# A change to a kernel

A Trainium2 kernel in Tile for eight cores. Each change is traced through the code before it is run; then its result is given, and at the end why.

## The inputs

From the reference program:

~~~python
D_MODEL = 1024
BATCH = 1
SEQ = 256
DEPTH = 1
CHUNK = 64
Q_BLOCK = 128
MIX_WIDTH = D_MODEL
FOX_HEAD_DIM = 64
FOX_WIDTH = MIX_WIDTH // 2
FOX_HEADS = FOX_WIDTH // FOX_HEAD_DIM
GLA_HEADS = 4
GLA_VAL_WIDTH = MIX_WIDTH - FOX_WIDTH
GLA_VAL_DIM = GLA_VAL_WIDTH // GLA_HEADS
GLA_KEY_WIDTH = GLA_VAL_WIDTH // 2
GLA_KEY_DIM = GLA_KEY_WIDTH // GLA_HEADS
GLA_GATE_RANK = 16
GLA_GATE_TAU = 16.0
N_EXPERTS = 32
TOP_K = 4
D_FF = D_MODEL
SWIGLU_LIMIT = 7.0
SWIGLU_ALPHA = 1.702
EPS = 1e-5
PROJ_SPLITS = (FOX_WIDTH, FOX_WIDTH, FOX_WIDTH, FOX_HEADS,
               GLA_KEY_WIDTH, GLA_KEY_WIDTH, GLA_VAL_WIDTH, GLA_GATE_RANK, GLA_VAL_WIDTH)
PROJ_WIDTH = sum(PROJ_SPLITS)
kernel_name = "hybrid_fox_gla_moe_block"
_drawn_inputs = setup_float32
def setup_float32(seed: int = 0) -> dict:
    key = jax.random.key(0)
    ks = jax.random.split(key, 20)
    f32 = jnp.float32
    nrm = lambda k, shape, s: jax.random.normal(k, shape, f32) * s
    return {
        "x": jax.random.normal(ks[0], (BATCH, SEQ, D_MODEL), f32),
        "norm1_g": 1.0 + nrm(ks[1], (DEPTH, D_MODEL), 0.02),
        "w_in": nrm(ks[2], (DEPTH, D_MODEL, PROJ_WIDTH), D_MODEL ** -0.5),
        "fox_f_bias": jnp.linspace(1.0, 5.0, FOX_HEADS, dtype=f32)[None] + nrm(ks[3], (DEPTH, FOX_HEADS), 0.1),
        "gla_gate_up": nrm(ks[4], (DEPTH, GLA_GATE_RANK, GLA_KEY_WIDTH), GLA_GATE_RANK ** -0.5),
        "gla_gate_bias": nrm(ks[5], (DEPTH, GLA_KEY_WIDTH), 0.1),
        "gla_norm_g": 1.0 + nrm(ks[6], (DEPTH, GLA_VAL_DIM), 0.02),
        "w_out": nrm(ks[7], (DEPTH, MIX_WIDTH, D_MODEL), MIX_WIDTH ** -0.5),
        "norm2_g": 1.0 + nrm(ks[8], (DEPTH, D_MODEL), 0.02),
        "router_w": nrm(ks[9], (DEPTH, D_MODEL, N_EXPERTS), D_MODEL ** -0.5),
        "router_b": nrm(ks[10], (DEPTH, N_EXPERTS), 0.01),
        "exp_w_in": nrm(ks[11], (DEPTH, N_EXPERTS, D_MODEL, 2 * D_FF), D_MODEL ** -0.5),
        "exp_b_in": nrm(ks[12], (DEPTH, N_EXPERTS, 2 * D_FF), 0.02),
        "exp_w_out": nrm(ks[13], (DEPTH, N_EXPERTS, D_FF, D_MODEL), D_FF ** -0.5),
        "exp_b_out": nrm(ks[14], (DEPTH, N_EXPERTS, D_MODEL), 0.02),
        "final_g": 1.0 + nrm(ks[15], (D_MODEL,), 0.02),
    }
def setup_float32(seed=0):
    import zlib
    import numpy as np
    out = dict(_drawn_inputs(seed))
    spreads = {}
    factors = {'exp_b_in': 5.509, 'exp_b_out': 6.386, 'final_g': 2.861}
    for name, (base, spread) in spreads.items():
        noise = np.random.default_rng([zlib.crc32(name.encode()), seed]).standard_normal(out[name].shape)
        drawn = base * np.exp(spread * noise) if base else spread * noise
        out[name] = __import__('jax').numpy.asarray(drawn.astype(out[name].dtype))
    for name, factor in factors.items():
        out[name] = (out[name] * factor).astype(out[name].dtype)
    return out
def setup_inputs():
    return {k: jnp.asarray(v).astype(jnp.bfloat16) for k, v in setup_float32(0).items()}
~~~

## The kernel

This version passes the check below.

~~~python
from contextlib import ExitStack
import concourse.bass as bass
from concourse import mybir
ALL = ("core_a", "core_b", "hbm")
BF = mybir.dt.bfloat16
F32 = mybir.dt.float32
HF = mybir.dt.float16
OP = mybir.AluOpType
AF = mybir.ActivationFunctionType
AX = mybir.AxisListType
RG = [list(range(8))]
EPS = 1e-5
CAP = 64
NEG = -1.0e30
DEPTH = 4
A2A = "R (S p) (g f) -> S (p g) R f"
AGP = "R (p g) f -> S (R p) (g f)"
PG = dict(p=16, g=8)
def input_shard_spec():
    return {
        "w_in": (None, ALL, None),
        "exp_w_in": (None, ALL, None, None),
        "exp_b_in": (None, ALL, None),
        "exp_w_out": (None, ALL, None, None),
        "exp_b_out": (None, ALL, None),
    }
def kernel(tc, ins, outs):
    nc = tc.nc
    V, A, G, PE, SP = nc.vector, nc.scalar, nc.gpsimd, nc.tensor, nc.sync
    ds = bass.ds
    out = outs[0]
    x = ins["x"]
    psp = SP.partition_id()
    pac = A.partition_id()
    pgp = G.partition_id()
    pdv = V.partition_id()
    def after(inst, prev, sync=False):
        cls = mybir.DependencyClass.Sync if sync else mybir.DependencyClass.NoSync
        tc.add_manual_dep(inst.ins, prev.ins.name,
                          mybir.DependencyInfo(cls, mybir.DependencyReason.DATA), reason="order")
    class Chain:
        def __init__(self):
            self.prev = None
        def __call__(self, inst):
            if self.prev is not None:
                after(inst, self.prev)
            self.prev = inst
            return inst
    peq, acq, dvq = Chain(), Chain(), Chain()
    with ExitStack() as stack:
        wp = stack.enter_context(tc.sbuf_pool(name="wring", bufs=1))
        sb = stack.enter_context(tc.sbuf_pool(name="keep", bufs=1))
        pp = stack.enter_context(tc.psum_pool(name="ps", bufs=8))
        mstack = ExitStack()
        mx = mstack.enter_context(tc.sbuf_pool(name="mix", bufs=1))
        def bank(dt=F32):
            return pp.tile([128, 512] if dt == F32 else [128, 1024], dt, tag="b", name="b")
        A.preload_act_table_set("natural_log_exp_and_others")
        wrow = mx.tile([128, 3096], BF, name="wrow")
        wdup = mx.tile([128, 8, 210], BF, name="wdup")
        W1 = mx.tile([128, 8, 192], BF, name="W1")
        W2 = mx.tile([128, 8, 128], BF, name="W2")
        W3 = mx.tile([128, 8, 210], BF, name="W3")
        X = [mx.tile([128, 1024], BF, name=f"X{a}") for a in range(2)]
        wi_ = ins["w_in"][0]
        SP.dma_start(out=wrow[:, 1536:3096], in_=wi_[:, 1536:3096])
        A.dma_start(out=wrow[:, 0:1536], in_=wi_[:, 0:1536])
        SP.dma_start(out=X[0][:], in_=x[0, 0:128, :])
        A.dma_start(out=X[1][:], in_=x[0, 128:256, :])
        d4 = wdup[:].rearrange("p (h t) f -> p h t f", t=2)
        def four(off):
            return wrow[:, off:off + 256].rearrange("p (h f) -> p h f", h=4).unsqueeze(2).to_broadcast([128, 4, 2, 64])
        V.tensor_copy(d4[:, :, :, 0:64], four(1544))
        V.tensor_copy(d4[:, :, :, 80:144], four(1800))
        rws = mx.tile([128, 32], BF, name="rws")
        rw = sb.tile([128, 8, 32], BF, name="rw")
        rwv = ins["router_w"][0].rearrange("(c g f) e -> c f g e", c=2, f=64)
        for c in range(2):
            A.dma_start(out=rws[c * 64:(c + 1) * 64, :].unsqueeze(1), in_=rwv[c, :, ds(pac, 1), :])
        gvs = wrow[:, 2056:2568].rearrange("p (h t f) -> p h t f", h=4, t=2)
        A.copy(d4[:, :, 0, 144:208], gvs[:, :, 1, :])
        A.copy(d4[:, :, 1, 144:208], gvs[:, :, 0, :])
        V.tensor_copy(wdup[:, :, 64:80], wrow[:, 2568:2584].unsqueeze(1).to_broadcast([128, 8, 16]))
        V.tensor_copy(wdup[:, :, 208:209], wrow[:, 1536:1544].unsqueeze(2))
        V.memset(wdup[:, :, 209:210], 0.0)
        with tc.collective(replica_groups=RG, shared_outs=[W1[:], W2[:], W3[:], rw[:]], sems=4) as cc:
            s1 = wrow[:, 0:1536].rearrange("p (s c) -> p s c", s=3)
            got = [cc.remote_dma_broadcast_einops(W1[:].rearrange("p r (s f) -> p r s f", s=3), s1, remote_sem=cc.sems[0],
                                                  rearrange="R p s (S f) -> S p R s f")]
            n3 = cc.remote_dma_broadcast_einops(W3[:], wdup[:].rearrange("p s f -> p (s f)"), remote_sem=cc.sems[2],
                                                rearrange="R p (S f) -> S p R f")
            n2 = 0
            for i, off in enumerate((2056, 2584)):
                n2 += cc.remote_dma_broadcast_einops(W2[:, :, i * 64:(i + 1) * 64], wrow[:, off:off + 512], remote_sem=cc.sems[1],
                                                     rearrange="R p (S f) -> S p R f")
            got += [n2, n3, cc.remote_dma_broadcast_einops(rw[:], rws[:], remote_sem=cc.sems[3], repeat="R p e -> S p R e")]
            for t, n, sm_ in zip((W1, W2, W3, rw), got, cc.sems):
                cc.wait_inc(sm_, n, acquire=[t[:]])
        wor = mx.tile([128, 1024], BF, name="wor")
        SP.dma_start(out=wor[0:64, :], in_=ins["w_out"][0, ds(psp * 64, 64), :])
        SP.dma_start(out=wor[64:128, :], in_=ins["w_out"][0, ds(psp * 64 + 512, 64), :])
        ident = sb.tile([128, 128], BF, name="ident")
        identf = sb.tile([128, 128], F32, name="identf")
        identh = sb.tile([128, 128], HF, name="identh")
        onesb = sb.tile([128, 128], BF, name="onesb")
        V.memset(onesb[:], 1.0)
        epst = sb.tile([128, 1], F32, name="epst")
        V.memset(epst[:], EPS)
        def sel(outap, inap, op, base, pattern, cm, fill=0.0):
            G.affine_select(out=outap, in_=inap, compare_op=op, fill=fill, base=base,
                            pattern=pattern, channel_multiplier=cm)
        sel(ident[:], onesb[:], OP.is_equal, 0, [[-1, 128]], 1)
        g1r = mx.tile([8, 128], BF, name="g1r")
        G.dma_start(out=g1r[:], in_=ins["norm1_g"][0].rearrange("(k p) -> k p", p=128))
        row = mx.tile([1, 65], BF, name="row")
        G.dma_start(out=row[:, 0:64], in_=ins["gla_norm_g"][0:1, ds((pgp % 2) * 64, 64)])
        G.dma_start(out=row[:, 64:65], in_=ins["fox_f_bias"][0:1, ds(pgp, 1)])
        gg = sb.tile([8, 2, 2, 64], BF, name="gg")
        for i, nm_ in enumerate((ins["norm2_g"][0], ins["final_g"])):
            G.dma_start(out=gg[:, i, :, :], in_=nm_.rearrange("(c g f) -> g c f", c=2, f=64))
        up = mx.tile([32, 64], BF, name="up")
        G.dma_start(out=up[0:16, :], in_=ins["gla_gate_up"][0, :, ds((pgp // 2) * 64, 64)])
        G.dma_start(out=up[16:17, :], in_=ins["gla_gate_bias"][0:1, ds((pgp // 2) * 64, 64)])
        V.tensor_copy(identh[:], ident[:])
        V.tensor_copy(identf[:], ident[:])
        nuinc = mx.tile([128, 256], BF, name="nuinc")
        V.memset(nuinc[:], -1.0)
        sel(nuinc[:, 0:128], nuinc[:, 0:128], OP.is_ge, 0, [[1, 128]], -1)
        m1 = mx.tile([128, 128], BF, name="m1")
        sel(m1[:], onesb[:], OP.is_gt, 0, [[-1, 128]], 1)
        m0 = mx.tile([128, 128], BF, name="m0")
        h0 = mx.tile([128, 128], BF, name="h0")
        V.memset(m0[64:128, :], 0.0)
        V.memset(h0[64:128, :], 0.0)
        V.memset(h0[0:64, :], 1.0)
        V.tensor_copy(m0[0:64, :], m1[0:64, :])
        negm = mx.tile([128, 128], BF, name="negm")
        V.memset(negm[:], 0.0)
        sel(negm[:], negm[:], OP.is_ge, 0, [[-1, 128]], 1, fill=NEG)
        glT = mx.tile([32, 256], HF, name="glT")
        V.memset(glT[:], 1.0)
        ustr = sb.tile([128, 128], BF, name="ustr")
        sel(ustr[:], onesb[:], OP.is_gt, 0, [[1, 128]], -1)
        iot = sb.tile([128, CAP], F32, name="iot")
        G.iota(iot[:], pattern=[[1, CAP]], base=1, channel_multiplier=0, allow_small_or_imprecise_dtypes=True)
        blk = sb.tile([128, 128], F32, name="blk")
        V.memset(blk[:], 1.0)
        bv = blk[:].rearrange("q (p g) -> q p g", g=8)
        sel(bv, bv, OP.is_ge, 0, [[-8, 16], [0, 8]], 1)
        sel(bv, bv, OP.is_ge, 7, [[8, 16], [0, 8]], -1)
        selb = sb.tile([128, 4, CAP], BF, name="selb")
        V.memset(selb[:], 1.0)
        sel(selb[:], selb[:], OP.is_equal, 0, [[-1, 4], [0, CAP]], 1)
        bi = sb.tile([128, 2048], BF, name="bi")
        V.memset(bi[:], 0.0)
        bo = sb.tile([128, 1024], BF, name="bo")
        V.memset(bo[:], 0.0)
        cT = sb.tile([128, 2, 128], HF, name="cT")
        V.memset(cT[:], 0.0)
        xo = sb.tile([128, 2, 2, 64], BF, name="xo")
        xov = x[0].rearrange("(a q) (c g f) -> a c q g f", a=2, c=2, f=64)
        for a in range(2):
            for c in range(2):
                G.dma_start(out=xo[:, a, c, :], in_=xov[a, c, ds(pgp * 16, 16), :, :])
        rb = sb.tile([32, 32], BF, name="rb")
        G.dma_start(out=rb[:], in_=ins["router_b"][0:1, :].to_broadcast([32, 32]))
        G.dma_start(out=bi[0:4, :], in_=ins["exp_b_in"][0])
        G.dma_start(out=bo[0:4, :], in_=ins["exp_b_out"][0])
        ss = mx.tile([128, 2], F32, name="ss")
        sq = mx.tile([128, 1024], BF, name="sq")
        r1 = mx.tile([128, 2], F32, name="r1")
        xn = [mx.tile([128, 1024], HF, name=f"xn{a}") for a in range(2)]
        g1p = bank(BF)
        PE.transpose(g1p[:, 0:8], g1r[:], ident[0:8, 0:8])
        g1T = mx.tile([128, 8], F32, name="g1T")
        V.tensor_copy(g1T[:], g1p[:, 0:8])
        xT = mx.tile([128, 8, 256], HF, name="xT")
        for a in range(2):
            A.activation(sq[:], X[a][:], AF.Square, accum_out=ss[:, a:a + 1])
            A.activation(r1[:, a:a + 1], ss[:, a:a + 1], AF.Ln, scale=1.0 / 1024, bias=epst[:, 0:1])
            A.activation(r1[:, a:a + 1], r1[:, a:a + 1], AF.Exp, scale=-0.5)
            V.tensor_scalar(xn[a][:], X[a][:], r1[:, a:a + 1], None, OP.mult)
            tp = bank(HF)
            for k in range(8):
                PE.transpose(tp[:, k * 128:(k + 1) * 128], xn[a][:, k * 128:(k + 1) * 128], identh[:])
            if a == 0:
                V.tensor_tensor(xT[:, :, 0:128], tp[:].rearrange("p (k t) -> p k t", k=8),
                                g1T[:].unsqueeze(2).to_broadcast([128, 8, 128]), OP.mult)
            else:
                for k in range(8):
                    A.activation(xT[:, k, 128:256], tp[:, k * 128:(k + 1) * 128], AF.Copy, scale=g1T[:, k:k + 1])
        pgt = bank()
        for k in range(8):
            PE.matmul(pgt[0:80, 0:256], W3[:, k, 0:80], xT[:, k, :], start=(k == 0), stop=(k == 7))
        gqT = mx.tile([64, 256], HF, name="gqT")
        V.tensor_copy(glT[0:16, :], pgt[64:80, 0:256])
        A.activation(gqT[:], pgt[0:64, 0:256], AF.Copy, scale=0.125)
        vv = mx.tile([128, 2, 64], HF, name="vv")
        gk = mx.tile([128, 2, 64], F32, name="gk")
        gv = mx.tile([128, 2, 128], HF, name="gv")
        go = mx.tile([128, 2, 64], F32, name="go")
        Z = mx.tile([128, 2, 65], F32, name="Z")
        prow = bank()
        PE.matmul(prow[:, 0:65], onesb[0:1, :], row[:], start=True, stop=True)
        ngf = mx.tile([128, 65], F32, name="ngf")
        V.tensor_copy(ngf[:], prow[:, 0:65])
        ng, fbf = ngf[:, 0:64], ngf[:, 64:65]
        pz = bank()
        for a in range(2):
            PE.matmul(pz[:, a * 64:(a + 1) * 64], glT[0:17, a * 128:(a + 1) * 128], up[0:17, :], start=True, stop=True)
        V.tensor_copy(Z[:, :, 0:64], pz[:, 0:128].rearrange("p (a c) -> p a c", a=2))
        pns = []
        for a in range(2):
            pn = bank()
            for k in range(8):
                xk = xT[:, k, a * 128:(a + 1) * 128]
                PE.matmul(pn[:, 0:129], xk, W3[:, k, 80:209], start=(k == 0), stop=False, skip_group_check=True)
                PE.matmul(pn[:, 129:193], xk, W1[:, k, 128:192], start=False, stop=False, skip_group_check=True)
                PE.matmul(pn[:, 193:321], xk, W2[:, k, :], start=False, stop=(k == 7), skip_group_check=True)
            V.tensor_scalar(Z[:, a, 64:65], pn[:, 128:129], fbf, None, OP.add)
            pns.append(pn)
        az = mx.tile([128, 2, 65], F32, name="az")
        ls = mx.tile([128, 2, 65], HF, name="ls")
        V.scalar_tensor_tensor(az[:], Z[:], -1.0, Z[:], OP.mult, OP.max)
        A.activation(az[:], az[:], AF.Exp, scale=-1.0)
        A.activation(az[:], az[:], AF.Ln, bias=1.0)
        V.scalar_tensor_tensor(ls[:], Z[:], 0.0, az[:], OP.min, OP.subtract)
        for a in range(2):
            pn = pns[a]
            V.tensor_copy(gk[:, a, :], pn[:, 0:64])
            V.tensor_copy(go[:, a, :], pn[:, 257:321])
            A.copy(gv[:, a, 0:64], pn[:, 193:257])
            A.copy(gv[:, a, 64:128], pn[:, 64:128])
            A.copy(vv[:, a, :], pn[:, 129:193])
        pqk = bank()
        for k in range(8):
            PE.matmul(pqk[:, 0:256], W1[:, k, 0:128], xT[:, k, :], start=(k == 0), stop=(k == 7))
        qT = mx.tile([64, 256], HF, name="qT")
        kT = mx.tile([64, 256], HF, name="kT")
        A.activation(qT[:], pqk[0:64, 0:256], AF.Copy, scale=0.125)
        V.tensor_copy(kT[:], pqk[64:128, 0:256])
        pk = bank()
        pkv = pk[:, 0:384].rearrange("p (i c) -> p i c", i=6)
        PE.matmul(pkv[:, 0:3, :], m1[:], ls[:, 0:1, 0:64].to_broadcast([128, 3, 64]), start=True, stop=False, skip_group_check=True)
        PE.matmul(pkv[:, 4, :], m1[:], ls[:, 1, 0:64], start=False, stop=False, skip_group_check=True)
        PE.matmul(pkv[:, 3:6:2, :], m0[:], ls[:, :, 0:64], start=False, stop=False, skip_group_check=True)
        PE.matmul(pkv[:, 1, :], h0[:], ls[:, 1, 0:64], start=False, stop=False, skip_group_check=True)
        PE.matmul(pkv[:, 2, :], onesb[:], ls[:, 1, 0:64], start=False, stop=True, skip_group_check=True)
        ek = mx.tile([128, 6, 64], F32, name="ek")
        A.activation(ek[:], pkv, AF.Exp, scale=1.0 / 16)
        kd = mx.tile([128, 6, 64], HF, name="kd")
        V.tensor_tensor(kd[:, 0:4, :], ek[:, 0:4, :], gk[:, 0:1, :].to_broadcast([128, 4, 64]), OP.mult)
        V.tensor_tensor(kd[:, 4:6, :], ek[:, 4:6, :], gk[:, 1:2, :].to_broadcast([128, 2, 64]), OP.mult)
        pr_ = mx.tile([128, 2, 256], F32, name="pr_")
        pb = mx.tile([128, 2, 256], HF, name="pb")
        sm = mx.tile([128, 2], F32, name="sm")
        nm = mx.tile([128, 2], F32, name="nm")
        sc = []
        for a in range(2):
            n = 128 * (a + 1)
            s_ = bank()
            PE.matmul(s_[:, 0:n], ls[:, 0, 64:65].to_broadcast([128, 128]), nuinc[:, 0:n], start=True, stop=False, skip_group_check=True)
            if a == 1:
                PE.matmul(s_[:, 128:256], ls[:, 1, 64:65].to_broadcast([128, 128]), nuinc[:, 0:128], start=False, stop=False, skip_group_check=True)
            PE.matmul(s_[:, a * 128:n], ident[:], negm[:], start=False, stop=False, skip_group_check=True)
            sc.append(s_)
        for a in range(2):
            n = 128 * (a + 1)
            s_ = sc[a]
            PE.matmul(s_[:, 0:n], qT[:, a * 128:(a + 1) * 128], kT[:, 0:n], start=False, stop=True, skip_group_check=True)
            V.tensor_reduce(nm[:, a:a + 1], s_[:, 0:n], AX.X, OP.max, negate=True)
            A.activation(pr_[:, a, 0:n], s_[:, 0:n], AF.Exp, bias=nm[:, a:a + 1], accum_out=sm[:, a:a + 1])
            V.reciprocal(sm[:, a:a + 1], sm[:, a:a + 1])
            V.tensor_scalar(pb[:, a, 0:n], pr_[:, a, 0:n], sm[:, a:a + 1], None, OP.mult)
        pst = bank()
        psv = pst[0:64, :].rearrange("p (j v) -> p j v", j=4)
        PE.matmul(psv[:, 1, :], kd[:, 0, :], gv[:, 0, :], start=True, stop=False, skip_group_check=True)
        PE.matmul(psv[:, 2, :], kd[:, 1, :], gv[:, 0, :], start=False, stop=False, skip_group_check=True)
        PE.matmul(psv[:, 3, :], kd[:, 2, :], gv[:, 0, :], start=False, stop=False, skip_group_check=True)
        PE.matmul(psv[:, 3, :], kd[:, 4, :], gv[:, 1, :], start=False, stop=False, skip_group_check=True)
        PE.matmul(psv[:, 0, :], kd[0:64, 3, :], gv[0:64, 0, :], start=False, stop=False, skip_group_check=True)
        PE.matmul(psv[:, 2, :], kd[0:64, 5, :], gv[0:64, 1, :], start=False, stop=True, skip_group_check=True)
        stb = mx.tile([64, 4, 128], HF, name="stb")
        V.tensor_copy(stb[:, 0:2, :], psv[:, 0:2, :])
        A.copy(stb[:, 2:4, :], psv[:, 2:4, :])
        po = bank()
        for j in range(4):
            a, h = j // 2, j % 2
            PE.matmul(po[h * 64:h * 64 + 64, a * 128:(a + 1) * 128], gqT[:, j * 64:(j + 1) * 64], stb[:, j, :],
                      start=True, stop=True)
        eg = mx.tile([128, 2, 64], F32, name="eg")
        G.tensor_scalar(eg[:], go[:], -80.0, None, OP.max)
        A.activation(eg[:], eg[:], AF.Exp, scale=-1.0)
        G.tensor_scalar(eg[:], eg[:], 1.0, None, OP.add)
        V.reciprocal(eg[:], eg[:])
        G.tensor_tensor(eg[:], eg[:], go[:], OP.mult)
        G.tensor_tensor(eg[:], eg[:], ng[:].unsqueeze(1).to_broadcast([128, 2, 64]), OP.mult)
        ptp = bank(HF)
        PE.transpose(ptp[:, 0:128], pb[:, 0, 0:128], identh[:])
        PE.transpose(ptp[:, 128:256], pb[:, 1, 0:128], identh[:])
        PE.transpose(ptp[:, 256:384], pb[:, 1, 128:256], identh[:])
        pT = mx.tile([128, 384], HF, name="pT")
        V.tensor_copy(pT[:], ptp[:, 0:384])
        feat = mx.tile([128, 256], HF, name="feat")
        pf = bank()
        PE.matmul(pf[0:64, 0:256], vv[:, 0, :], pT[:, 0:256], start=True, stop=False, skip_group_check=True)
        PE.matmul(pf[0:64, 128:256], vv[:, 1, :], pT[:, 256:384], start=False, stop=True, skip_group_check=True)
        A.copy(feat[0:64, :], pf[0:64, 0:256])
        so = mx.tile([128, 2], F32, name="so")
        for a in range(2):
            A.activation(sq[:, 0:128], po[:, a * 128:(a + 1) * 128], AF.Square, accum_out=so[:, a:a + 1])
        A.activation(so[:], so[:], AF.Ln, scale=1.0 / 128, bias=epst[:, 0:1])
        A.activation(so[:], so[:], AF.Exp, scale=-0.5)
        gl = mx.tile([128, 2, 64], HF, name="gl")
        ptg = bank(HF)
        for a in range(2):
            V.scalar_tensor_tensor(gl[:, a, :], po[:, a * 128:a * 128 + 64], so[:, a:a + 1], eg[:, a, :], OP.mult, OP.mult)
            PE.transpose(ptg[0:64, a * 128:(a + 1) * 128], gl[:, a, :], identh[:])
        V.tensor_copy(feat[64:128, :], ptg[0:64, 0:256])
        s8 = mx.tile([8, 16, 8], BF, name="s8")
        V.tensor_copy(s8[:], ident[0:8, 0:8].unsqueeze(1).to_broadcast([8, 16, 8]))
        pgg = bank()
        PE.matmul(pgg[:, 0:256], s8[:].rearrange("i p g -> i (p g)"), gg[:].rearrange("g i c f -> g (i c f)"), start=True, stop=True)
        ggt = sb.tile([128, 2, 2, 64], BF, name="ggt")
        V.tensor_copy(ggt[:], pgg[:, 0:256].rearrange("p (i c f) -> p i c f", i=2, c=2))
        g2t, gft = ggt[:, 0, :, :], ggt[:, 1, :, :]
        part = [sb.tile([128, 2, 512], HF, name=f"part{c}", tag=f"part{c}") for c in range(2)]
        recv = [sb.tile([128, 8, 2, 64], HF, name=f"recv{c}") for c in range(2)]
        with tc.collective(replica_groups=RG, shared_outs=[recv[0][:], recv[1][:]], sems=2) as cc:
            inc = [0, 0]
            for c in range(2):
                for a in range(2):
                    pw = bank()
                    PE.matmul(pw[:], feat[:, a * 128:(a + 1) * 128], wor[:, c * 512:(c + 1) * 512], start=True, stop=True)
                    V.tensor_copy(part[c][:, a, 0:256], pw[:, 0:256])
                    A.copy(part[c][:, a, 256:512], pw[:, 256:512])
                    inc[c] += cc.remote_dma_broadcast_einops(recv[c][:, :, a, :], part[c][:, a, :], remote_sem=cc.sems[c],
                                                             rearrange=A2A, sizes=PG)
            for c in range(2):
                cc.wait_inc(cc.sems[c], inc[c], acquire=[recv[c][:]])
        mstack.close()
        eb = stack.enter_context(tc.sbuf_pool(name="exp", bufs=1, reuse_waits="tile"))
        sq2 = eb.tile([128, 128], BF, name="sq2")
        hh = sb.tile([128, 2, 2, 64], F32, name="hh")
        s2 = sb.tile([128, 2], F32, name="s2")
        r2 = sb.tile([128, 2], F32, name="r2")
        n2f = sb.tile([128, 2, 2, 64], F32, name="n2f")
        n2b = sb.tile([128, 2, 2, 64], HF, name="n2b")
        N2 = [sb.tile([128, 1024], HF, name=f"N2_{a}") for a in range(2)]
        cmb = sb.tile([32, 32], F32, name="cmb")
        N2c = sb.tile([128, 2, 32], F32, name="N2c")
        nTh = sb.tile([128, 2, 128], HF, name="nTh")
        nTl = sb.tile([128, 2, 128], HF, name="nTl")
        def sum8(rc, dst, add):
            ph = bank()
            for r in range(8):
                PE.matmul(ph[:, 0:128], ident[:], rc[:, r, :, :], start=(r == 0), stop=(r == 7))
            V.tensor_tensor(dst, ph[:, 0:128].rearrange("p (a f) -> p a f", a=2), add, OP.add)
        with tc.collective(replica_groups=RG, shared_outs=[N2[0][:], N2[1][:], N2c[:]], sems=2) as cc:
            for c in range(2):
                sum8(recv[c], hh[:, :, c, :], xo[:, :, c, :])
            for a in range(2):
                A.activation(sq2[:], hh[:, a, :, :], AF.Square, accum_out=s2[:, a:a + 1])
            pb_ = bank()
            PE.matmul(pb_[:, 0:2], blk[:], s2[:], start=True, stop=True)
            A.activation(r2[:], pb_[:, 0:2], AF.Ln, scale=1.0 / 1024, bias=epst[:, 0:1])
            A.activation(r2[:], r2[:], AF.Exp, scale=-0.5)
            inc1 = 0
            pnt = bank()
            for a in range(2):
                V.scalar_tensor_tensor(n2f[:, a, :, :], hh[:, a, :, :], r2[:, a:a + 1], g2t, OP.mult, OP.mult)
                A.copy(n2b[:, a, :, :], n2f[:, a, :, :])
                for c in range(2):
                    inc1 += cc.remote_dma_broadcast_einops(N2[a][:, c * 512:(c + 1) * 512], n2b[:, a, c, :], remote_sem=cc.sems[0],
                                                           repeat=AGP, sizes=PG)
                PE.transpose(pnt[:, a * 128:(a + 1) * 128], n2f[:, a, :, :].rearrange("p c f -> p (c f)"), identf[:])
            pntv = pnt[:, 0:256].rearrange("p (a q) -> p a q", a=2)
            V.tensor_copy(nTh[:], pntv)
            V.tensor_tensor(nTl[:], pntv, nTh[:], OP.subtract)
            plg = bank()
            i = 0
            for t in (nTh, nTl):
                for g in range(8):
                    lv = t[:].rearrange("f a (p g) -> f g a p", g=8)[:, g, :, :]
                    PE.matmul(plg[0:32, 0:32], lv, rw[:, g, :], start=(i == 0), stop=(i == 15))
                    i += 1
            lg = sb.tile([32, 32], F32, name="lg")
            V.tensor_tensor(lg[:], plg[0:32, 0:32], rb[:], OP.add)
            m8 = sb.tile([32, 8], F32, name="m8")
            V.max(m8[:], lg[:])
            nmx = sb.tile([32, 1], F32, name="nmx")
            V.tensor_scalar(nmx[:], m8[:, 0:1], -1.0, None, OP.mult)
            ex = sb.tile([32, 32], F32, name="ex")
            lastexp = A.activation(ex[:], lg[:], AF.Exp, bias=nmx[:, 0:1])
            gs = sb.tile([32, 1], F32, name="gs")
            exm = sb.tile([32, 32], F32, name="exm")
            V.scalar_tensor_tensor(exm[:], lg[:], m8[:, 3:4], ex[:], OP.is_ge, OP.mult, accum_out=gs[:, 0:1])
            V.reciprocal(gs[:], gs[:])
            V.tensor_scalar(cmb[:], exm[:], gs[:, 0:1], None, OP.mult)
            inc2 = cc.remote_dma_broadcast_einops(N2c[:], cmb[:], remote_sem=cc.sems[1], repeat="R (a p) e -> S (R p) a e",
                                                  sizes=dict(p=16, a=2))
            cc.wait_inc(cc.sems[0], inc1, acquire=[N2[0][:], N2[1][:]])
            cc.wait_inc(cc.sems[1], inc2, acquire=[N2c[:]])
        silu_set = A.preload_act_table(AF.Silu)
        after(silu_set, lastexp)
        chunks = {}
        order = []
        for pr in range(2):
            for e in (2 * pr, 2 * pr + 1):
                order += [("i", e, k, 0) for k in range(8)]
            for q in range(4):
                order += [("o", pr, h, q) for h in range(2)]
        prev = []
        def issue(dst, src, free=False):
            d = SP.dma_start(out=dst, in_=src)
            if len(prev) >= DEPTH and not free:
                after(d, prev[-DEPTH], sync=True)
            prev.append(d)
            return d
        for key in order:
            kind, e, k, c = key
            t = wp.tile([128, 2048], BF, tag="w", name="w", bufs=29)
            if kind == "i":
                for hf in range(2):
                    issue(t[:, hf * 1024:(hf + 1) * 1024], ins["exp_w_in"][0, e, k * 128:(k + 1) * 128, hf * 1024:(hf + 1) * 1024])
            else:
                tv = t[:].rearrange("p (e j f) -> p e j f", e=2, j=4)
                nj = 2 if key == order[-1] else 4
                for j0 in range(0, 4, nj):
                    for i in range(2):
                        r0 = k * 512 + j0 * 128
                        src = ins["exp_w_out"][0, 2 * e + i, r0:r0 + nj * 128, c * 256:(c + 1) * 256].rearrange("(j p) f -> p j f", p=128)
                        d = issue(tv[:, i, j0:j0 + nj, :], src, free=(nj == 2 and i + j0 > 0))
                        if i == 0 and j0 == 0 and key == order[-2]:
                            gate = d
            chunks[key] = t
        cl = eb.tile([128, 2, 4], F32, name="cl")
        mk = eb.tile([128, 2, 4], HF, name="mk")
        nsel = N2c[:, :, ds(pdv * 4, 4)]
        V.tensor_scalar(mk[:], nsel, 0.0, None, OP.is_gt)
        V.tensor_copy(cl[:], nsel)
        ppos = bank()
        PE.matmul(ppos[:, 0:8], ustr[:], mk[:].rearrange("p a e -> p (a e)"), start=True, stop=False, skip_group_check=True)
        PE.matmul(ppos[:, 4:8], onesb[:], mk[:, 0, :], start=False, stop=True, skip_group_check=True)
        pos = eb.tile([128, 2, 4], F32, name="pos")
        V.scalar_tensor_tensor(pos[:], ppos[:, 0:8].rearrange("p (a e) -> p a e", a=2), 1.0, mk[:], OP.add, OP.mult)
        ovm = eb.tile([128, 8], HF, name="ovm")
        V.tensor_scalar(ovm[:], pos[:].rearrange("p a e -> p (a e)"), float(CAP), None, OP.is_gt)
        pov = bank()
        PE.matmul(pov[:, 0:8], onesb[:], ovm[:], start=True, stop=True)
        ovs = eb.tile([1, 1], F32, name="ovs")
        V.tensor_reduce(ovs[:], pov[0:1, 0:8], AX.X, OP.max)
        extra = eb.tile([128, 2, 1024], HF, name="extra")
        ovi = eb.tile([1, 1], mybir.dt.int32, name="ovi")
        V.tensor_scalar(ovi[:], ovs[:], 0.0, None, OP.is_gt)
        P = eb.tile([128, 2, 4, CAP], HF, name="P")
        Pg = eb.tile([128, 2, 4, CAP], HF, name="Pg")
        for a in range(2):
            V.tensor_tensor(P[:, a, :, :], iot[:].unsqueeze(1).to_broadcast([128, 4, CAP]),
                            pos[:, a, :].unsqueeze(2).to_broadcast([128, 4, CAP]), OP.is_equal)
        xg = eb.tile([128, 8, 4 * CAP], HF, name="xg")
        for kk in range(4):
            px = bank()
            for k2 in range(2):
                k = kk * 2 + k2
                for a in range(2):
                    PE.matmul(px[:, k2 * 256:(k2 + 1) * 256], N2[a][:, k * 128:(k + 1) * 128],
                              P[:, a, :, :].rearrange("p e s -> p (e s)"), start=(a == 0), stop=(a == 1))
            (V.tensor_copy if kk % 2 == 0 else A.copy)(xg[:, 2 * kk:2 * kk + 2, :], px[:].rearrange("p (k s) -> p k s", k=2))
        clb = eb.tile([128, 2, 4], HF, name="clb")
        PgT = eb.tile([128, 2, 256], HF, name="PgT")
        ysb = [[eb.tile([128, 256], HF, name=f"ysb{pr}{q}") for q in range(4)] for pr in range(2)]
        def gates():
            V.tensor_copy(clb[:], cl[:])
            for a in range(2):
                pgi = G.tensor_tensor(Pg[:, a, :, :], P[:, a, :, :], cl[:, a, :].unsqueeze(2).to_broadcast([128, 4, CAP]), OP.mult)
            after(G.memset(extra[:], 0.0), pgi)
            ptt = bank(HF)
            for pr in range(2):
                for a in range(2):
                    PE.transpose(ptt[:, pr * 256 + a * 128:pr * 256 + a * 128 + 128],
                                 Pg[:, a, 2 * pr:2 * pr + 2, :].rearrange("p e s -> p (e s)"), identh[:])
            V.tensor_copy(PgT[:], ptt[:, 0:512].rearrange("p (r t) -> p r t", r=2))
            pct = bank(HF)
            for a in range(2):
                PE.transpose(pct[0:4, a * 128:(a + 1) * 128], clb[:, a, :], identh[:])
            V.tensor_copy(cT[0:4, :, :], pct[0:4, 0:256].rearrange("p (a t) -> p a t", a=2))
        part2 = [[sb.tile([128, 512], HF, name=f"pt2{c}{a}") for a in range(2)] for c in range(2)]
        recv2 = [[sb.tile([128, 8, 64], HF, name=f"rc2{c}{a}") for a in range(2)] for c in range(2)]
        h2 = eb.tile([128, 2, 64], F32, name="h2")
        sq3 = eb.tile([128, 64], F32, name="sq3")
        hg = eb.tile([128, 2, 2, 64], F32, name="hg")
        s3 = eb.tile([128, 2, 2], F32, name="s3")
        r3 = eb.tile([128, 2], F32, name="r3")
        ob = [eb.tile([128, 2, 64], BF, name=f"ob{a}") for a in range(2)]
        def warm(t, n):
            for _ in range(n):
                peq(PE.matmul(t[:], ident[:], bo[:, 0:512], start=True, stop=True))
        def warm64(t, n):
            for _ in range(n):
                peq(PE.matmul(t[0:64, 0:256], ident[:, 0:64], bo[:, 0:256], start=True, stop=True))
        def gemm1(e, each=None):
            pg, pl = bank(), bank()
            def dst(m):
                return (pg if m < 8 else pl)[:, (m % 8) * 64:(m % 8) * 64 + 64]
            for m in range(16):
                peq(PE.matmul(dst(m), bi[:, m * 128:(m + 1) * 128], selb[:, e, :], start=(m % 8 == 0), stop=False, skip_group_check=True))
            for k in range(8):
                w = chunks[("i", e, k, 0)]
                for m in range(16):
                    peq(PE.matmul(dst(m), w[:, m * 128:(m + 1) * 128], xg[:, k, e * CAP:(e + 1) * CAP],
                                  start=False, stop=(k == 7), skip_group_check=True))
                if each is not None:
                    each(k)
            gm = eb.tile([128, 512], F32, name="gm", bufs=2)
            lm = eb.tile([128, 512], F32, name="lm", bufs=2)
            uu = eb.tile([128, 512], F32, name="uu", bufs=2)
            ac = eb.tile([128, 512], HF, name="ac", bufs=2)
            V.tensor_scalar(gm[:], pg[:], 7.0, None, OP.min)
            si = A.activation(uu[:], gm[:], AF.Silu, scale=1.702)
            V.tensor_scalar(lm[:], pl[:], 7.0, -7.0, OP.min, OP.max)
            V.scalar_tensor_tensor(ac[:], lm[:], 1.0, uu[:], OP.add, OP.mult)
            return ac, si
        def gemm2(pr, q, h, py, acts):
            w = chunks[("o", pr, h, q)][:].rearrange("p (e j f) -> p e j f", e=2, j=4)
            for jj in range(4):
                j = h * 4 + jj
                for i in range(2):
                    peq(PE.matmul(py[i * 64:i * 64 + 64, 0:256], acts[i][:, j * 64:(j + 1) * 64], w[:, i, jj, :],
                                  start=(j == 0), stop=(j == 7)))
        def overflow():
            gx = eb.tile([128, 2, 4], F32, name="gx")
            acf = eb.tile([128, 256], HF, name="acf")
            xTf = [sb.tile([128, 4, 256], HF, name=f"xTf{i}", tag=f"part{i}") for i in range(2)]
            actT = [sb.tile([128, 2, 256], HF, name=f"actT{i}", tag=f"fin{i // 2}{i % 2}") for i in range(4)]
            V.scalar_tensor_tensor(gx[:], pos[:], float(CAP), cl[:], OP.is_gt, OP.mult)
            for kk in range(4):
                px = bank()
                for k2 in range(2):
                    for a in range(2):
                        k = kk * 2 + k2
                        PE.matmul(px[:, k2 * 256 + a * 128:k2 * 256 + a * 128 + 128], N2[a][:, k * 128:(k + 1) * 128], identh[:], start=True, stop=True)
                V.tensor_copy(xTf[kk // 2][:, (kk % 2) * 2:(kk % 2) * 2 + 2, :], px[:].rearrange("p (k t) -> p k t", k=2))
            def wload2(src, off):
                t = eb.tile([128, 8, 256], BF, name="wf", bufs=2)
                G.dma_start(out=t[:], in_=src.rearrange("(k p) c -> p k c", p=128)[:, :, off:off + 256])
                return t
            for e in range(4):
                one = selb[:, e, 0:1].to_broadcast([128, 128])
                for sl in range(4):
                    o0, o1 = sl * 256, 1024 + sl * 256
                    wg, wl = wload2(ins["exp_w_in"][0, e], o0), wload2(ins["exp_w_in"][0, e], o1)
                    for a in range(2):
                        ph = bank()
                        PE.matmul(ph[:, 0:256], one, bi[:, o0:o0 + 256], start=True, stop=False, skip_group_check=True)
                        PE.matmul(ph[:, 256:512], one, bi[:, o1:o1 + 256], start=False, stop=False, skip_group_check=True)
                        for k in range(8):
                            xk = xTf[k // 4][:, k % 4, a * 128:(a + 1) * 128]
                            PE.matmul(ph[:, 0:256], xk, wg[:, k, :], start=False, stop=(k == 7), skip_group_check=True)
                            PE.matmul(ph[:, 256:512], xk, wl[:, k, :], start=False, stop=(k == 7), skip_group_check=True)
                        gm = eb.tile([128, 512], F32, name="gm", bufs=2)
                        lm = eb.tile([128, 512], F32, name="lm", bufs=2)
                        uu = eb.tile([128, 512], F32, name="uu", bufs=2)
                        V.tensor_scalar(gm[:, 0:256], ph[:, 0:256], 7.0, None, OP.min)
                        A.activation(uu[:, 0:256], gm[:, 0:256], AF.Silu, scale=1.702)
                        V.tensor_scalar(lm[:, 0:256], ph[:, 256:512], 7.0, -7.0, OP.min, OP.max)
                        V.scalar_tensor_tensor(acf[:], lm[:, 0:256], 1.0, uu[:, 0:256], OP.add, OP.mult)
                        pt = bank(HF)
                        for i in range(2):
                            PE.transpose(pt[:, i * 128:(i + 1) * 128], acf[:, i * 128:(i + 1) * 128], identh[:])
                        V.tensor_copy(actT[sl][:, :, a * 128:(a + 1) * 128], pt[:, 0:256].rearrange("p (i t) -> p i t", i=2))
                for q in range(4):
                    w2 = wload2(ins["exp_w_out"][0, e], q * 256)
                    for a in range(2):
                        py = bank()
                        for j in range(8):
                            PE.matmul(py[:, 0:256], actT[j // 2][:, j % 2, a * 128:(a + 1) * 128], w2[:, j, :], start=(j == 0), stop=(j == 7))
                        gm = eb.tile([128, 512], F32, name="gm", bufs=2)
                        V.tensor_scalar(gm[:, 0:256], py[:, 0:256], gx[:, a, e:e + 1], 1.0 / 1.702, OP.mult, OP.mult)
                        xs = extra[:, a, q * 256:(q + 1) * 256]
                        V.tensor_tensor(xs, xs, gm[:, 0:256], OP.add)
        acts = [gemm1(0)[0], gemm1(1)[0]]
        gates()
        ET = mybir.EngineType
        engs = (ET.PE, ET.Activation, ET.DVE, ET.Pool)
        flag = nc.values_load(ovi[0:1, 0:1], engines=engs, min_val=0, max_val=1)
        before = peq.prev
        for arm in tc.Switch({e: flag for e in engs}, 2):
            peq.prev = before
            if arm == 1:
                overflow()
            for q in range(4):
                py = bank()
                for h in range(2):
                    gemm2(0, q, h, py, acts)
                if q % 2 == 0:
                    V.tensor_scalar(ysb[0][q][:], py[:, 0:256], 1.0 / 1.702, None, OP.mult)
                else:
                    A.activation(ysb[0][q][:], py[:, 0:256], AF.Copy, scale=1.0 / 1.702)
        peq.prev = None
        fin = [[sb.tile([128, 512], BF, name=f"fin{a}{c}", tag=f"fin{a}{c}") for c in range(2)] for a in range(2)]
        with tc.collective(replica_groups=RG, shared_outs=[recv2[c][a][:] for c in range(2) for a in range(2)], sems=3) as cc:
            a2, _ = gemm1(2)
            pas, phs, pys = {}, [], []
            def each(k):
                if 3 < k:
                    c, a = (k - 4) // 2, k % 2
                    t = pas[c, a] = bank()
                    peq(PE.matmul(t[:], cT[:, a, :], bo[:, c * 512:(c + 1) * 512], start=True, stop=False, skip_group_check=True))
                    peq(PE.matmul(t[:], identh[:], extra[:, a, c * 512:(c + 1) * 512], start=False, stop=False, skip_group_check=True))
                    for q in range(2):
                        peq(PE.matmul(t[:, q * 256:(q + 1) * 256], PgT[:, 0, a * 128:(a + 1) * 128], ysb[0][2 * c + q][:],
                                      start=False, stop=False, skip_group_check=True))
                if k == 7:
                    for a in range(2):
                        phs.append(bank())
                        peq(PE.matmul(phs[a][:, 0:128], identf[:], hh[:, a, :, :], start=True, stop=False, skip_group_check=True))
                    pys.append(bank())
                    warm(pys[0], 2)
            a3, lastsilu = gemm1(3, each)
            acts = [a2, a3]
            sqs = A.preload_act_table_set("sqrt_and_others")
            after(sqs, lastsilu)
            def total(c):
                p0, p1 = (phs[a][:, c * 64:(c + 1) * 64] for a in range(2))
                for a in range(2):
                    for r in range(8):
                        peq(PE.matmul(phs[a][:, c * 64:(c + 1) * 64], identh[:], recv2[c][a][:, r, :], start=False, stop=(r == 7), skip_group_check=True))
                A.activation(sq2[:, 0:64], p0, AF.Square, accum_out=s3[:, c, 0:1])
                dvq(V.tensor_copy(h2[:, c, :], p1))
                dvq(V.scalar_tensor_tensor(sq3[:], h2[:, c, :], 1.0, h2[:, c, :], OP.mult, OP.mult, accum_out=s3[:, c, 1:2]))
                dvq(V.tensor_tensor(hg[:, 0, c, :], p0, gft[:, c, :], OP.mult))
                dvq(V.tensor_tensor(hg[:, 1, c, :], h2[:, c, :], gft[:, c, :], OP.mult))
            inc = [0, 0, 0]
            def combine(q):
                c, hs = q // 2, slice((q % 2) * 256, (q % 2) * 256 + 256)
                for a in range(2):
                    peq(PE.matmul(pas[c, a][:, hs], PgT[:, 1, a * 128:(a + 1) * 128], ysb[1][q][:], start=False, stop=True, skip_group_check=True))
                    (V.tensor_copy if a == 0 else A.copy)(part2[c][a][:, hs], pas[c, a][:, hs])
                    if q == 1:
                        after(G.tensor_copy(part2[0][a][0:1, 0:2], part2[0][a][0:1, 0:2]), gate, sync=True)
                    if q % 2 == 1:
                        inc[c + c * a] += cc.remote_dma_broadcast_einops(recv2[c][a][:], part2[c][a][:], remote_sem=cc.sems[c + c * a],
                                                                         rearrange=A2A, sizes=PG)
            for q in range(4):
                if q > 0:
                    pys.append(bank())
                py = pys[q]
                if q < 3:
                    warm64(py, 2)
                    gemm2(1, q, 0, py, acts)
                    if q > 0:
                        combine(q - 1)
                    gemm2(1, q, 1, py, acts)
                    V.tensor_scalar(ysb[1][q][:], py[:, 0:256], 1.0 / 1.702, None, OP.mult)
                else:
                    halves = [py, bank()]
                    warm64(py, 2)
                    def mm(h, i, j):
                        w = chunks[("o", 1, h, 3)][:].rearrange("p (e j f) -> p e j f", e=2, j=4)
                        for z in range(2):
                            peq(PE.matmul(halves[z][i * 64:i * 64 + 64, 0:128], acts[i][:, j * 64:(j + 1) * 64],
                                          w[:, i, j % 4, z * 128:(z + 1) * 128], start=(j == 0), stop=(j == 7)))
                    for j in range(4):
                        for i in range(2):
                            mm(0, i, j)
                    combine(2)
                    for j in (4, 6):
                        for i in range(2):
                            mm(1, i, j)
                            mm(1, i, j + 1)
                    V.tensor_scalar(ysb[1][3][:, 0:128], halves[0][:, 0:128], 1.0 / 1.702, None, OP.mult)
                    A.activation(ysb[1][3][:, 128:256], halves[1][:, 0:128], AF.Copy, scale=1.0 / 1.702)
            combine(3)
            cc.wait_inc(cc.sems[0], inc[0], acquire=[recv2[0][0][:], recv2[0][1][:]])
            total(0)
            for a in range(2):
                cc.wait_inc(cc.sems[1 + a], inc[1 + a], acquire=[recv2[1][a][:]])
        with tc.collective(replica_groups=RG, shared_outs=[fin[a][c][:] for a in range(2) for c in range(2)], sems=4) as cc:
            pb3 = bank()
            warm(pb3, 2)
            peq(PE.matmul(pb3[:, 0:2], blk[:], s3[:, 0, :], start=True, stop=False))
            total(1)
            peq(PE.matmul(pb3[:, 0:2], blk[:], s3[:, 1, :], start=False, stop=True))
            sr = A.activation(r3[:], pb3[:, 0:2], AF.Sqrt, scale=1.0 / 1024, bias=epst[:, 0:1])
            after(sr, sqs)
            V.reciprocal(r3[:], r3[:])
            V.tensor_scalar(ob[0][:], hg[:, 0, :, :], r3[:, 0:1], None, OP.mult)
            A.activation(ob[1][:], hg[:, 1, :, :], AF.Copy, scale=r3[:, 1:2])
            pieces = [(a, c) for a in range(2) for c in range(2)]
            got = [cc.remote_dma_broadcast_einops(fin[a][c][:], ob[a][:, c, :], remote_sem=cc.sems[n], repeat=AGP, sizes=PG)
                   for n, (a, c) in enumerate(pieces)]
            for n, (a, c) in enumerate(pieces):
                cc.wait_inc(cc.sems[n], got[n], acquire=[fin[a][c][:]])
                (SP if n % 2 == 0 else A).dma_start(out=out[0, a * 128:(a + 1) * 128, c * 512:(c + 1) * 512], in_=fin[a][c][:])
~~~

## The check

Each version is built for the chip and then run in the instruction-level simulator with its race detector on. The run must end, and the outputs must be finite and agree with the reference within bounds. A version can fail by a data race, a semaphore race, a deadlock, NaN or inf, wrong values, a read of memory that it has not written, or a refusal by the build. The simulator fills memory that was never written with NaN and refuses most reads of bytes that still belong to an earlier tile. Tile gives a tile its slot at its first write; tiles of one tag take their slots in the order in which the code first writes them, while other ready work may be reordered; a deadlock over slots is found when the kernel is built.

## Change 1, to the kernel above

~~~diff
--- before.py
+++ after.py
@@ -499,19 +499,25 @@
         def warm64(t, n):
             for _ in range(n):
                 peq(PE.matmul(t[0:64, 0:256], ident[:, 0:64], bo[:, 0:256], start=True, stop=True))
-        def gemm1(e, each=None):
-            pg, pl = bank(), bank()
+        def gemm1_part(e, st, ks, each=None):
+            if not st:
+                st += [bank(), bank()]
             def dst(m):
-                return (pg if m < 8 else pl)[:, (m % 8) * 64:(m % 8) * 64 + 64]
-            for m in range(16):
-                peq(PE.matmul(dst(m), bi[:, m * 128:(m + 1) * 128], selb[:, e, :], start=(m % 8 == 0), stop=False, skip_group_check=True))
-            for k in range(8):
+                return st[m // 8][:, (m % 8) * 64:(m % 8) * 64 + 64]
+            if ks[0] == 0:
+                for m in range(16):
+                    peq(PE.matmul(dst(m), bi[:, m * 128:(m + 1) * 128], selb[:, e, :], start=(m % 8 == 0), stop=False, skip_group_check=True))
+            for k in ks:
                 w = chunks[("i", e, k, 0)]
                 for m in range(16):
                     peq(PE.matmul(dst(m), w[:, m * 128:(m + 1) * 128], xg[:, k, e * CAP:(e + 1) * CAP],
                                   start=False, stop=(k == 7), skip_group_check=True))
                 if each is not None:
                     each(k)
+        def gemm1(e, each=None, st=None, ks=range(8)):
+            st = [] if st is None else st
+            gemm1_part(e, st, ks, each)
+            pg, pl = st
             gm = eb.tile([128, 512], F32, name="gm", bufs=2)
             lm = eb.tile([128, 512], F32, name="lm", bufs=2)
             uu = eb.tile([128, 512], F32, name="uu", bufs=2)
@@ -581,6 +587,8 @@
                         V.tensor_tensor(xs, xs, gm[:, 0:256], OP.add)
         acts = [gemm1(0)[0], gemm1(1)[0]]
         gates()
+        st2 = []
+        gemm1_part(2, st2, range(2))
         ET = mybir.EngineType
         engs = (ET.PE, ET.Activation, ET.DVE, ET.Pool)
         flag = nc.values_load(ovi[0:1, 0:1], engines=engs, min_val=0, max_val=1)
@@ -600,7 +608,7 @@
         peq.prev = None
         fin = [[sb.tile([128, 512], BF, name=f"fin{a}{c}", tag=f"fin{a}{c}") for c in range(2)] for a in range(2)]
         with tc.collective(replica_groups=RG, shared_outs=[recv2[c][a][:] for c in range(2) for a in range(2)], sems=3) as cc:
-            a2, _ = gemm1(2)
+            a2, _ = gemm1(2, st=st2, ks=range(2, 8))
             pas, phs, pys = {}, [], []
             def each(k):
                 if 3 < k:
~~~

### Trace

1. The diff, hunk by hunk.
 - Hunk 1 splits `gemm1` into `gemm1_part(e, st, ks, each)`, which takes two tag "b" banks into `st` if it is empty, runs the bias matmuls if `ks[0] == 0`, and runs the `k` loop over `ks`. The remaining `gemm1(e, each, st, ks)` calls it, unpacks `pg, pl = st` and keeps the activation tail.
 - Hunk 2 adds `st2 = []` and `gemm1_part(2, st2, range(2))` after `gates()` and before `values_load` and the Switch. It touches two PSUM banks, `bi`, `selb`, `xg` and chunks `("i",2,0,0)` and `("i",2,1,0)`.
 - Hunk 3 makes the call in the collective `gemm1(2, st=st2, ks=range(2, 8))`.

2. Names and arguments. `gemm1(0)` and `gemm1(1)` pass `st=None`, so a new list is made on each call, `ks=range(8)`, `ks[0]` is 0 and the bias runs. `gemm1(3, each)` binds `each` by position, and `each(k)` still fires for k = 0..7. `gemm1(2, st=st2, ks=range(2, 8))` finds `st2` holding two tiles, allocates nothing, and skips the bias because `ks[0]` is 2. `dst(m)` uses `st[m // 8]`: m = 0..7 goes to the first bank, m = 8..15 to the second, at columns `(m % 8) * 64`. That is the old mapping.

3. Accumulation values for expert 2. Bias m = 0 carries `start=True` on bank 0 and m = 8 on bank 1; the other bias matmuls find cleared bits and overwrite. Then k = 0 and k = 1 add, the Switch runs, and k = 2..7 add, with `stop` at k = 7. Could something clear the bits while the group stands open? The Trainium skill's PSUM page says a `first_mm` matmul clears the whole 2 KiB bank on the quadrants it writes, and only that bank. Each `bank()` tile is 128 by 512 fp32 or 128 by 1024 of a 2-byte dtype, exactly 2 KiB a partition, so another tile's `start=True` in the arms lands in a different bank. The sums are complete: bias plus eight k terms, each once.

4. Order across the Switch. `peq.prev = None` after the arms removes the chain edge into the k = 2 matmuls. Can k = 2 pass ahead of k = 1 or the bias? `dst(m)` at k = 2 overlaps `dst(m)` at k = 1, so Tile's access tracking keeps write after write on that tile. The k = 1 matmul for m sits in the peq chain behind all 16 bias matmuls, including both `start=True` ones. On TensorE the same skill page states that matmuls start and complete in program order. Order holds.

5. Operands written before the early read. `xg` is written for all kk = 0..3 before `gemm1(0)`, with data edges. `bi` is memset and then rows 0..3 are loaded; `selb` is set early. All are already read by `gemm1(0)`. The chunks are indices in `order`: each pr has 16 "i" and 8 "o" entries, so `("i",2,0,0)` is tile 24 and `("i",2,1,0)` is tile 25. Their DMAs are traced before the use, so the reads wait for them.

6. Does the early wait on tiles 24 and 25 close a cycle? The w ring has `bufs=29`, so tiles 0..28 take slots with no release. SP issues in order, and `after(d, prev[-DEPTH], sync=True)` only waits on earlier DMAs. Tile 25 is therefore loaded with no help from PE. Tiles 29..44 need the 16 releases of experts 0 and 1, all before the Switch. Tiles 45..47 need three more: formerly these came from tiles 16, 17, 18 read in the arms. Now tiles 24 and 25 also become free before the Switch. That can only bring a release forward; PE before the Switch waits for nothing past tile 25. `gate` is the first DMA of tile 46, whose slot needs at most reads within the Switch, well ahead of the `G.tensor_copy` that waits on it. No cycle appears.

7. PSUM slots during the Switch. Tag "b" has 8 banks and two are now held across it, leaving 6. Older tiles are `ppos`, `pov`, the `px` four, `pg`/`pl` for experts 0 and 1, and `ptt`, `pct`; each has its last reader before the Switch in code. First writes by order: `ptt`, `pct`, then the two `st2` banks. `ptt` needs `Pg` from GpSimd, which needs only `P` and `cl`; `pct` needs `clb`. Neither depends on expert 2, so the order cannot deadlock.
 Arm 0 takes four `py` tiles, each read by V or A inside its arm. Arm 1 adds `overflow()`: `px` is read by `tensor_copy`; `ph` is live with nothing but `pt` after it; `py` is read by `tensor_scalar`. At most a few are live at once, and no step needs seven together. Six suffice.

8. PSUM slots after the Switch. In `gemm1(3)` the tiles are `st` 2, `pas` 4 at k = 4..7, `phs` 2 at k = 7, then `pys[0]`: nine against eight. Could the held pair for expert 2 make it eleven? Those are read by `V.tensor_scalar(gm[:], pg[:], ...)` and the `lm` line of `gemm1(2)`, which depend only on k = 7 of expert 2, before `gemm1(3)` begins. They free as before. The ninth tile waits for expert 3's `gm` read, placed after the k = 7 matmuls and depending on no `warm`. The tally is what it was: the pair is taken earlier, not released later.

9. Bank collisions and races. While `st2` is open only PE touches those banks; DVE and ACT in the arms read `py`, `px`, `ph`, `pt` in other banks, since two live tiles never share one. The tail's DVE reads of `pg` and `pl` depend on the last k = 7 writes, which are outside the arms and run on either path.

10. The peq chain at the Switch. `before = peq.prev` is now expert 2's k = 1, m = 15 matmul; each arm's first `gemm2` gets a NoSync edge on it. It is on PE and earlier in the stream, so the edge is satisfied. `values_load` on PE follows; `ovi` comes from DVE work that does not depend on expert 2.

11. SBUF tiles: no new tile. `gm`, `lm`, `uu`, `ac` keep `bufs=2`, and expert 2's tail still runs after the arms, so `acts` read in the arms are not displaced earlier than before.

12. Weighing. No fault was found. The riskiest new access is the open accumulation in two banks held across the Switch; the full-bank tile from `bank()` and the overlapping `dst(m)` writes close it, and the six remaining banks cover both arms. The residual risk is builder behaviour for a PSUM tile live over a Switch. The forecast is that the version passes.

Verdict before the run: it passes the check (chance of passing: 88 in 100).

### Result

The version deadlocked.

~~~text
concourse.bass_interp.DeadlockException: Deadlock detected!
Tile b_1174 (needed by I-1173, BassTileSwitchBlock from kernel.py::596) is waiting for a slot of tag 'b' (without tag= or offset=, a tile's tag is its name) of pool 'ps' (bufs=8); only 2 of that tag's slots are held (by b_1110, b_1111), but this control-flow block can't start until as many are free as its body uses.
If the tiles on a line above must be live at the same time, raise bufs= for their tag or give some of them another tag.
Core 0, ins I-2897, InstTensorScalarPtr from kernel.py::525 deadlocked waiting for instruction I-2717, InstTensorScalarPtr from kernel.py::585 to start in instruction I-2897
Core 0, ins I-2898, InstActivation from kernel.py::526 deadlocked waiting for instruction I-2897, InstTensorScalarPtr from kernel.py::525 to complete in instruction I-2898
Core 0, ins I-2898, InstActivation from kernel.py::526 deadlocked waiting for instruction I-2608, InstActivation from kernel.py::571 to start in instruction I-2898
Core 0, ins I-2899, InstTensorScalarPtr from kernel.py::527 deadlocked waiting for instruction I-2609, InstTensorScalarPtr from kernel.py::572 to start in instruction I-2899
Core 0, ins I-2900, InstTensorScalarPtr from kernel.py::528 deadlocked waiting for instruction I-2899, InstTensorScalarPtr from kernel.py::527 to complete in instruction I-2900
Core 0, ins I-2900, InstTensorScalarPtr from kernel.py::528 deadlocked waiting for instruction I-2898, InstActivation from kernel.py::526 to complete in instruction I-2900
Core 0, ins I-2903, InstMatmult from kernel.py::509 deadlocked waiting for instruction I-1229, InstMatmult from kernel.py::535 to start in instruction I-2903
Core 0, ins I-2903, InstMatmult from kernel.py::509 deadlocked waiting for instruction I-2774, InstMatmult from kernel.py::535 to start in instruction I-2903
[cut]
~~~

## Trying a fix

The message says the Switch at line 596 needs b_1174 of tag "b" and cannot start although only b_1110 and b_1111 are held: the block wants as many free slots as its body uses, hence more than six of eight. The two held are likely `st2`, taken by the added `gemm1_part(2, st2, range(2))` and read only at lines 525 and 527, after the arms. Those reads, and expert 3's bias at 509, wait for instructions in the block (585, 571, 572, 535), which waits for the pair. The list is cut. Step 7 counted live tiles instead. PSUM has eight banks, so this repair keeps the pair outside the tag that the arms use: six banks for "b", two for "s". Six would leave `pys[0]` stuck behind pair, `pas` and `phs`; `phs` therefore follows expert 2 in "s".

~~~diff
--- before.py
+++ after.py
@@ -54,6 +54,6 @@
         mstack = ExitStack()
         mx = mstack.enter_context(tc.sbuf_pool(name="mix", bufs=1))
-        def bank(dt=F32):
-            return pp.tile([128, 512] if dt == F32 else [128, 1024], dt, tag="b", name="b")
+        def bank(dt=F32, tag="b"):
+            return pp.tile([128, 512] if dt == F32 else [128, 1024], dt, tag=tag, name=tag, bufs=6 if tag == "b" else 2)
         A.preload_act_table_set("natural_log_exp_and_others")
         wrow = mx.tile([128, 3096], BF, name="wrow")
@@ -502,5 +502,5 @@
         def gemm1_part(e, st, ks, each=None):
             if not st:
-                st += [bank(), bank()]
+                st += [bank(tag="s" if e == 2 else "b") for _ in range(2)]
             def dst(m):
                 return st[m // 8][:, (m % 8) * 64:(m % 8) * 64 + 64]
@@ -622,5 +622,5 @@
                 if k == 7:
                     for a in range(2):
-                        phs.append(bank())
+                        phs.append(bank(tag="s"))
                         peq(PE.matmul(phs[a][:, 0:128], identf[:], hh[:, a, :, :], start=True, stop=False, skip_group_check=True))
                     pys.append(bank())
~~~

No "b" tile now lives across the Switch, so its body can have all six slots. Space stays 6 + 2 = 8 banks. In `gemm1(3)` the pair and four `pas` fill "b"; `pys[0]` waits for the `gm` read, as before. `phs` waits for expert 2's reads. Earlier phases keep at most four or five banks live. The risks are a tighter early schedule and a body that demands over six; both look small. Chance of passing: 86 in 100.

The patched version passed the check.

The run confirms that two banks in "s" take the expert 2 pair out of the arms' tag and that six "b" slots suffice; it was not run on a chip. It cures the fault and keeps the early k = 0 and 1. "stuck behind pair" is wrong: expert 3's pair frees on its own reads, and four `pas` plus two `phs` would fill six. Given up: two of eight banks for overlap elsewhere.

## Why change 1 failed

By the message, a control-flow block starts only with as many free slots as its body uses. Arm 1 makes 104 `bank()` tiles: 4 `px`, 96 over four experts, and 4 `py`. That suggests a demand of every slot the tag has, though the message gives no number. Before the change, no tag "b" tile written before the Switch was read after it, so all slots could come free.

On a chip. The build stops while the instructions are being ordered, so no program exists and nothing reaches a chip.

The trace in hindsight. Step 7 went wrong. It said "At most a few are live at once, and no step needs seven together. Six suffice." That counted tiles alive at one moment and assumed that the arms could start with six free slots and recycle them. A Switch is scheduled as one discrete unit, and here its body's slots of tag "b" have to be free before it starts. Multiplying out the loops of `overflow()` and setting the result beside the two held slots exposes the conflict. Six are enough in the patched version only because there they are the whole of tag "b" and none is held.

Step 8's "the pair is taken earlier, not released later" is true of the code order but passes over the block: earlier taking is what puts the pair across it. Its claim that the pair's reads "depend only on k = 7 of expert 2" is false: the message has the `gm` line of the tail wait for the `gm` write of `overflow()`, and the two share the tag "gm" with `bufs=2`. "They free as before" falls with it. Step 12 named "builder behaviour for a PSUM tile live over a Switch" as the residual risk but did not follow it, and its "the six remaining banks cover both arms" repeats the error of step 7. Step 6's ring count holds.

To carry over. When a change keeps a pool tile live across a Tile Switch whose arms do not use it, compare the tag's remaining slots with what the arms' bodies claim as a whole, by counting the tiles first written in them up to `bufs`, and not with the peak number of tiles live at once.
